# A change to a kernel

A Trainium2 kernel in raw Bass. Each change is traced through the code before it is run; then its result is given, and at the end why.

## The inputs

From the reference program:

~~~python
D_MODEL = 1024
BATCH = 1
SEQ = 512
DEPTH = 1
DEC_BATCH = 8
DEC_SEQ = 4
PAST_LEN = 2048
PAGE_SIZE = 128
POOL_WINDOWS = (2, 4, 8, 16)
N_POOL_GROUPS = len(POOL_WINDOWS)
POOL_GROUP = D_MODEL // 8
POOL_WIDTH = N_POOL_GROUPS * POOL_GROUP
POOL_BUF = max(POOL_WINDOWS) - 1
N_HEADS = 8
N_KV_HEADS = 2
HEAD_DIM = 64
GROUP = N_HEADS // N_KV_HEADS
Q_WIDTH = N_HEADS * HEAD_DIM
KV_WIDTH = N_KV_HEADS * HEAD_DIM
WINDOW = 128
ROPE_THETA = 10000.0
N_BRANCH = 2
IN_WIDTH = POOL_WIDTH + Q_WIDTH + 2 * KV_WIDTH + N_BRANCH * D_MODEL
D_FF = ((8 * D_MODEL // 3 + 127) // 128) * 128
ALPHA = (2.0 * DEPTH) ** 0.25
BETA = (8.0 * DEPTH) ** -0.25
LN_EPS = 1e-5
NEG_INF = -1e30
kernel_name = "hybrid_pool_swa_macaron_deepnorm_step"
_drawn_inputs = setup_inputs
def setup_inputs(seed: int = 0) -> dict:
    key = jax.random.key(seed)
    ks = jax.random.split(key, 32)
    f32 = jnp.float32
    wb = min(WINDOW, PAST_LEN)
    def nrm(k, shape, scale):
        return jax.random.normal(k, shape, f32) * scale
    L = DEPTH
    return {
        "x_prompt": nrm(ks[0], (BATCH, SEQ, D_MODEL), 1.0),
        "x_sample": nrm(ks[1], (DEC_BATCH, DEC_SEQ, D_MODEL), 1.0),
        "cache_pool_u": nrm(ks[2], (L, DEC_BATCH, POOL_BUF, POOL_WIDTH), 1.0),
        "cache_k_win": nrm(ks[3], (L, DEC_BATCH, wb, N_KV_HEADS, HEAD_DIM), 1.0),
        "cache_v_win": nrm(ks[4], (L, DEC_BATCH, wb, N_KV_HEADS, HEAD_DIM), 1.0),
        "w_in": nrm(ks[5], (L, D_MODEL, IN_WIDTH), D_MODEL ** -0.5),
        "pool_w_grp": nrm(ks[6], (L, N_POOL_GROUPS, POOL_GROUP, POOL_GROUP), POOL_GROUP ** -0.5),
        "pool_scale": 1.0 + nrm(ks[7], (L, POOL_WIDTH), 0.1),
        "attn_sinks": nrm(ks[8], (L, N_HEADS), 0.5),
        "w_pool_out": nrm(ks[9], (L, POOL_WIDTH, D_MODEL), POOL_WIDTH ** -0.5),
        "w_attn_out": nrm(ks[10], (L, Q_WIDTH, D_MODEL), Q_WIDTH ** -0.5),
        "w_out": nrm(ks[11], (L, D_MODEL, D_MODEL), BETA * D_MODEL ** -0.5),
        "ffn1_w1": nrm(ks[12], (L, D_MODEL, D_FF), D_MODEL ** -0.5),
        "ffn1_w3": nrm(ks[13], (L, D_MODEL, D_FF), D_MODEL ** -0.5),
        "ffn1_w2": nrm(ks[14], (L, D_FF, D_MODEL), BETA * D_FF ** -0.5),
        "ffn2_w1": nrm(ks[15], (L, D_MODEL, D_FF), D_MODEL ** -0.5),
        "ffn2_w3": nrm(ks[16], (L, D_MODEL, D_FF), D_MODEL ** -0.5),
        "ffn2_w2": nrm(ks[17], (L, D_FF, D_MODEL), BETA * D_FF ** -0.5),
        "ln1_g": 1.0 + nrm(ks[18], (L, D_MODEL), 0.02),
        "ln1_b": nrm(ks[19], (L, D_MODEL), 0.02),
        "ln2_g": 1.0 + nrm(ks[20], (L, D_MODEL), 0.02),
        "ln2_b": nrm(ks[21], (L, D_MODEL), 0.02),
        "ln3_g": 1.0 + nrm(ks[22], (L, D_MODEL), 0.02),
        "ln3_b": nrm(ks[23], (L, D_MODEL), 0.02),
    }
def setup_inputs(seed=0):
    import zlib
    import numpy as np
    out = dict(_drawn_inputs(seed))
    spreads = {}
    factors = {'attn_sinks': 48.981,
     'ln1_g': 2.865,
     'ln1_b': 2.783,
     'ln2_g': 7.78,
     'ln2_b': 16.409,
     'ln3_g': 22.589,
     'ln3_b': 23.235}
    for name, (base, spread) in spreads.items():
        noise = np.random.default_rng([zlib.crc32(name.encode()), seed]).standard_normal(out[name].shape)
        drawn = base * np.exp(spread * noise) if base else spread * noise
        out[name] = __import__('jax').numpy.asarray(drawn.astype(out[name].dtype))
    for name, factor in factors.items():
        out[name] = (out[name] * factor).astype(out[name].dtype)
    return out
~~~

## The kernel

This version passes the check below. Parts that the changes do not touch are left out, as marked.

~~~python
from contextlib import ExitStack
import numpy as np
import concourse.bass as bass
from concourse import mybir
P = 128
D = 1024
KD = D // P
SEQ = 512
DB, DS = 8, 4
NS = DB * DS
T = SEQ + NS
C = T // 2
# ... lines 13 to 17 left out
NG = len(WINDOWS)
BUF = 15
SEG = BUF + DS
LINE = BUF + SEQ + DB * SEG
H, KV, HD = 8, 2, 64
GQ = H // KV
WIN = 128
NBLK = SEQ // WIN
CTXK = DB * WIN
SKEYS = CTXK + NS
# ... lines 28 to 33 left out
SLOTS = 4
RAWS = 4
# ... lines 36 to 44 left out
F32 = mybir.dt.float32
F32R = mybir.dt.float32r
ALU = mybir.AluOpType
# ... lines 48 to 53 stand in the diff
          18: ["PV2"], 19: ["Sa"], 20.5: ["Sb"], 21: ["T3"], 22: ["PV3"], 24: ["Ta"], 25: ["Tb"], 27: ["PVs"]}
POOLED_AT = {7: (3, 2), 8: (1, 0)}
# ... lines 56 to 70 left out
def program(nc, a, out):
    ctx = ExitStack()
    with ctx:
        def sb(name, shape, dt=F32, where=None):
            return (where or ctx).enter_context(nc.sbuf_tensor(name, shape, dt))
        def sem(name):
            return ctx.enter_context(nc.semaphore(name))
        act_hi = sb("act_hi", [P, KD, T], F32R)
        act_lo = sb("act_lo", [P, KD, T], F32R)
        y = sb("y", [P, KD, T])
        ring_hi = sb("ring_hi", [P, SLOTS, KD, P], F32R)
        ring_lo = sb("ring_lo", [P, SLOTS, KD, P], F32R)
        raw = sb("raw", [P, RAWS, KD, P])
        band = sb("band", [P, 2 * WIN])
        smask = sb("smask", [P, SKEYS])
        ident = sb("ident", [P, P])
# ... lines 87 to 103 left out
        MAX, NEG_MAX, SINK, SUM, DEN, REC = range(6)
        with ExitStack() as ffn_mem:
# ... lines 106 to 108 left out
            with ExitStack() as x_mem:
                xin = sb("xin", [P, len(TOK_TILES), D], F32, x_mem)
# ... lines 111 to 142 left out
        uctx = p1[:, 0:POOLW]
        rows_u = p0[:, 0:2 * POOLW].rearrange("p (a n) -> p a n", a=2)
# ... lines 145 to 151 stand in the diff
        mixer_in = sem("mixer_in")
        hi_done = sem("hi_done")
        lo_done = sem("lo_done")
        mm_done = [sem(f"mm_done{c}") for c in range(2)]
# ... lines 156 to 173 left out
        aff_done = [sem(f"aff_done{c}") for c in range(2)]
        act_ready = [sem(f"act_ready{c}") for c in range(2)]
# ... lines 176 to 181 stand in the diff
        q_new_done = sem("q_new_done")
        z_done = sem("z_done")
# ... lines 184 to 192 left out
        side_stored = sem("side_stored")
        stored = sem("stored")
# ... lines 195 to 200 stand in the diff
                    return KD if (u - base) % (UP + DOWN) < UP else KF
            m = u - MIX_BASE
# ... lines 203 to 228 left out
        def _(sp):
            def w_tiles(w, k0, kn):
                return w[0, k0 * P:(k0 + kn) * P, :].rearrange("(k p) n -> p k n", p=P)
            def load(slot, src, kn, cols):
                first = kn // 2 if kn <= KD else KD
                sp.dma_start(raw[:, slot, 0:first, :], src[:, 0:first, cols]).then_inc(raw_in[slot], 16)
                dst = raw[:, slot, first:kn, :] if kn <= KD else ext_raw[:, slot, :, :]
                sp.dma_start(dst, src[:, first:kn, cols]).then_inc(raw_in[slot], 16)
            def raw_free(u):
                if not isinstance(u, int) or u >= RAWS:
                    sp.wait_ge(lo_done, u - (RAWS - 1))
            def ffn_loads(base, w1, w3, w2):
                w1k, w3k = w_tiles(w1, 0, KD), w_tiles(w3, 0, KD)
# ... lines 242 to 247 stand in the diff
                                 slice(c0 + n // 2 * P, c0 + (n // 2 + 1) * P))
                    with sp.Fori(1, (KF - 1) // 2) as i:
                        for n in range(4):
                            raw_free(i * 4 + (b + 2 + n))
                            load((b + 2 + n) % RAWS, (w1k, w3k)[n % 2], KD,
                                 bass.ds(i * (2 * P) + (c0 + (1 + n // 2) * P), P))
                    w2k = w_tiles(w2, half * KF, KF)
                    with sp.Fori(0, DOWN // 4) as o:
# ... lines 256 to 268 stand in the diff
            wo_k = w_tiles(a["w_out"], 0, KD)
            first_cols = [g * P for g in reversed(range(NG))] + [VOFF, KOFF]
            for m in range(MIX1):
# ... lines 272 to 275 left out
                if m < U_Q:
                    load(slot, win_k, KD, slice(first_cols[m], first_cols[m] + P))
                elif m < U_GA:
                    for kv in range(KV):
                        c0 = QOFF + kv * GQ * HD + (m - U_Q) * HD
                        sp.dma_start(raw[:, slot, :, kv * HD:(kv + 1) * HD],
                                     win_k[:, :, c0:c0 + HD]).then_inc(raw_in[slot], 16)
                elif not is_proj(m):
                    c0 = GOFF + (m >= U_GB) * D + o * P
                    load(slot, win_k, KD, slice(c0, c0 + P))
                elif m < U_GB:
                    load(slot, wpo_k, NG, slice(o * P, o * P + P))
                else:
                    for kv in range(KV):
                        src = a["w_attn_out"][0, kv * GQ * HD:(kv + 1) * GQ * HD, o * P:o * P + P]
                        sp.dma_start(raw[kv * HD:(kv + 1) * HD, slot, 0:GQ, :],
                                     src.rearrange("(j d) n -> d j n", d=HD)).then_inc(raw_in[slot], 16)
            for o in range(KD):
                raw_free(WO_BASE + o)
                load((WO_BASE + o) % RAWS, wo_k, KD, slice(o * P, o * P + P))
            ffn_loads(FFN2_BASE, a["ffn2_w1"], a["ffn2_w3"], a["ffn2_w2"])
            for i, (t0, n, _) in enumerate(TOK_TILES):
                sp.wait_ge(yout_done, i + 4)
                if i >= 3:
                    sp.wait_ge(yout_v_done, i - 2)
                dst = out["y_prompt"][0, t0:t0 + n, :] if t0 < SEQ else out["y_sample"].rearrange("b t d -> (b t) d")
                sp.dma_start(dst, xin[0:n, i, :]).then_inc(stored, 16)
            sp.wait_ge(stored, 16 * len(TOK_TILES))
# ... lines 304 to 310 stand in the diff
            pool.dma_start(p0[6 * KD:VEC_ROWS, 0:P], a["pool_scale"][0].rearrange("(g p) -> g p", p=P)) \
                .then_inc(vec_in, 16)
            loads = [(mean_w[:, :], a["c_mean"]), (band[:, :], a["c_band"]), (smask[:, :], a["c_smask"]),
                     (sinks[:, :], a["attn_sinks"][0:1, :].broadcast_to([P, H]))]
            for j in range(GQ):
                src = a["attn_sinks"][0:1, :].rearrange("a (k j) -> a j k", j=GQ)[:, j, :]
                loads.append((sinks_s[j * NS:(j + 1) * NS, :], src.broadcast_to([NS, KV])))
            assert len(loads) == CONST_DMAS
            for dst, src in loads:
                pool.dma_start(dst, src, allow_slow_non_contiguous=True).then_inc(consts_in, 16)
            def norm_sums(l, c, o):
                if 1 <= o < KD - 1:
# ... lines 323 to 325 left out
                    elif l:
# ... lines 327 to 329 left out
                    first = y[:, 0, tok(c)] if o == 1 else fsum[:, c, :]
                    pool.tensor_tensor(fsum[:, c, :], first, y[:, o, tok(c)], ALU.add).then_inc(fsum_done[c], 1)
# ... lines 332 to 341 left out
            pool.wait_ge(mm_done[0], UP)
            for name, src, n in (("k_win_sample", "cache_k_win", WIN), ("v_win_sample", "cache_v_win", WIN),
# ... lines 344 to 352 stand in the diff
            all_norm_sums(0)
            pool.wait_ge(mm_done[0], FFN_UNITS)
            pool.wait_ge(mm_done[1], FFN_UNITS)
# ... lines 356 to 367 left out
            for n, g in enumerate(reversed(range(NG))):
# ... lines 369 to 373 left out
                src = line[:, g, :]
                for i in range(g + 1):
# ... lines 376 to 379 left out
                    dst = wins[:, 2 + n if i == g else i % 2, :]
                    ins = pool.tensor_tensor(dst[:, lo:LINE], src[:, lo:LINE], src[:, lo - sh:LINE - sh], ALU.add)
                    ins.then_inc(win_done if i == g else win_step, 1)
                    steps += i < g
                    src = dst
# ... lines 385 to 401 left out
        def _(act):
            def split(u, kn, at=None):
                s, r = (u if at is None else at) % SLOTS, (u if at is None else at) % RAWS
                act.wait_ge(raw_in[r], u * (32 // RAWS) + (32 - r * (32 // RAWS)))
                if at is not None or u >= SLOTS:
                    act.wait_ge(mm_done[1], u - (SLOTS - 1))
                n = min(kn, KD)
                ins = act.activation(ring_hi[:, s, 0:n, :], raw[:, r, 0:n, :], ACT.Copy)
                if kn > KD:
                    ins = act.activation(ext_hi[:, s, :, :], ext_raw[:, r, :, :], ACT.Copy)
                ins.then_inc(hi_done, 1)
# ... lines 413 to 438 left out
            def through(u, c, func, at=None, scale=1.0):
                act.wait_ge(mm_done[c], u + 1)
# ... lines 441 to 443 left out
            def residual(u, c, n, scale):
                if n:
                    act.wait_ge(y_done[c], n)
                through(u, c, ACT.Copy, scale=scale)
            def ffn(l, base, y_n):
                for half in range(2):
                    b = base + half * (UP + DOWN)
                    def up_step(s, u, kn):
# ... lines 452 to 455 left out
                        if kn:
                            split(u + 2, kn, at=b + s + 2)
# ... lines 458 to 467 left out
                            up_step(2 + j, i * 4 + (b + 2 + j), KD)
                    for s in range(18, UP + LAG):
# ... lines 470 to 476 stand in the diff
                            residual(b + s, 0, y_n + s, 0.5)
                            if half == 1:
# ... lines 479 to 481 left out
                        if s >= LAG:
# ... lines 483 to 485 left out
                            if half == 1 and s == DOWN + 1:
                                norm_affine(l, 0)
# ... lines 488 to 510 stand in the diff
                bank = bank_of(u, c)
                if m < U_V:
                    act.wait_ge(mm_done[c], u + 1)
                    act.wait_ge(evac[c], u)
                    n = C if c == 0 else SEQ - C
                    ins = act.activation(line[:, NG - 1 - m, BUF + c * C:BUF + c * C + n], psum[:, bank, 0:n], ACT.Copy)
                    if c == 1:
                        seg = line[:, NG - 1 - m, BUF + SEQ:LINE].rearrange("p (b s) -> p b s", s=SEG)[:, :, BUF:SEG]
                        act.activation(seg, psum[:, bank, n:C].rearrange("p (b s) -> p b s", s=DS), ACT.Copy)
                        ins = act.activation(u_new[:, NG - 1 - m, :], psum[:, bank, n:C], ACT.Copy)
                    ins.then_inc(evac[c], 1)
                elif m == U_V:
                    act.wait_ge(mm_done[c], u + 1)
                    act.wait_ge(evac[c], u)
                    act.activation(vT[:, tok(c)], psum[:, bank, 0:C], ACT.Copy).then_inc(evac[c], 1)
                elif U_GA <= m < U_PA:
                    act.wait_ge(mm_done[c], u + 1)
                    act.wait_ge(evac[c], u)
                    act.activation(m1[:, m - U_GA, tok(c)], psum[:, bank, 0:C], ACT.Sigmoid).then_inc(evac[c], 1)
                elif m >= U_GB and not is_proj(m):
                    through(u, c, ACT.Sigmoid)
            def copy_out(dst, src):
                act.activation(dst, src, ACT.Copy).then_inc(att_free, 1)
# ... lines 534 to 586 left out
            for s in range(MIX1 + LAG):
# ... lines 588 to 594 left out
                if s >= LAG:
                    epilogue(s - LAG, 1)
                    split(MIX_BASE + s + 2, unit_kind(MIX_BASE + s + 2))
                beside(s)
            for s in range(KD + LAG):
# ... lines 600 to 604 left out
                if s >= LAG:
# ... lines 606 to 609 left out
                    for u in splits(WO_BASE, s, fourth=True):
                        split(u, unit_kind(u))
            ffn(2, FFN2_BASE, 3 * DOWN)
            norm_std(2, 1)
            for c in range(2):
# ... lines 615 to 621 stand in the diff
        @block.vector
        def _(dve):
            steps = [0]
            def step(ins):
                ins.then_inc(v_step, 1)
                steps[0] += 1
                dve.wait_ge(v_step, steps[0])
            def split(u, kn, at=None):
                s, r = (u if at is None else at) % SLOTS, (u if at is None else at) % RAWS
                dve.wait_ge(hi_done, u + 1)
                n = min(kn, KD)
                ins = dve.tensor_tensor(ring_lo[:, s, 0:n, :], raw[:, r, 0:n, :], ring_hi[:, s, 0:n, :], ALU.subtract)
                if kn > KD:
                    ins = dve.tensor_tensor(ext_lo[:, s, :, :], ext_raw[:, r, :, :], ext_hi[:, s, :, :], ALU.subtract)
                ins.then_inc(lo_done, 1)
            def hidden(u, c, n, f, at):
                dve.wait_ge(mm_done[c], u + 1)
# ... lines 639 to 644 left out
                hi = hid_hi[:, f, tok(c)] if isinstance(f, int) else hid_hi[:, bass.ds(f, 1), tok(c)]
                lo = hid_lo[:, f, tok(c)] if isinstance(f, int) else hid_lo[:, bass.ds(f, 1), tok(c)]
                v = tmp_v[:, c, :] if isinstance(f, int) else tmp_v[:, c:c + 1, :]
                dve.tensor_copy(hi, v).then_inc(hid_hi_done[c], 1)
                dve.wait_ge(hid_hi_done[c], n + 1)
                dve.tensor_tensor(lo, v, hi, ALU.subtract).then_inc(hid_done[c], 1)
# ... lines 651 to 671 left out
            def norm_center(l, c):
                dve.wait_ge(stats_done[c], l + 1)
                bank = stat_bank(l, c)
# ... lines 675 to 679 left out
                dve.tensor_tensor(s, psum[:, bank ^ 1, 0:C], s, ALU.subtract).then_inc(var_done[c], 1)
                for half in halves:
                    ins = dve.tensor_tensor(half, half, mean, ALU.subtract)
                ins.then_inc(center_done[c], 1)
# ... lines 684 to 686 left out
            def norm_scale(l, c):
                dve.wait_ge(center_done[c], l + 1)
                dve.wait_ge(rec_done[c], l + 1)
                if l == 2:
                    r = stat[:, c:c + 1, :].broadcast_to([P, 2, C])
                    for i in range(KD // 2):
                        pair = y[:, 2 * i:2 * i + 2, tok(c)]
                        dve.tensor_tensor(pair, pair, r, ALU.mult).then_inc(norm_done[c], 1)
                    return
                for o in range(KD + 2):
                    if o < KD:
                        dve.scalar_tensor_tensor(out=y[:, o, tok(c)], in0=y[:, o, tok(c)],
                                                 scalar=ln_gb[:, 2 * l, o:o + 1], in1=stat[:, c, :],
                                                 op0=ALU.mult, op1=ALU.mult).then_inc(norm_done[c], 1)
                    if o >= 2:
                        k = o - 2
                        dve.wait_ge(aff_done[c], KD * l + k + 1)
# ... lines 704 to 716 stand in the diff
                    def up_step(s, u, n, kn, f=None):
                        f = s // 2 if f is None else f
# ... lines 719 to 722 left out
                        if kn:
                            split(u + 2, kn, at=b + s + 2)
                    if l == 2 and half == 0:
                        norm_center(1, 1)
                        split(b + 3, KD)
# ... lines 728 to 738 left out
                    for s in range(DOWN + LAG):
# ... lines 740 to 747 left out
                        if s >= LAG:
# ... lines 749 to 752 left out
                                norm_reciprocal(l, 0)
                            if half == 1 and s == DOWN + 1:
# ... lines 755 to 764 stand in the diff
                dve.wait_ge(evac[c], u)
                dve.wait_ge(evac[1 - c], u - LAG if c == 0 else u + LAG + 1)
                x = psum[:, bank_of(u, c), 0:C]
                step(dve.tensor_tensor(tmp_v[:, c, :], x, cos_sin[:, 0, tok(c)], ALU.mult))
                half = HD // 2
                for q in range(0, P, half):
                    to = q + half if q % HD == 0 else q - half
                    ins = dve.tensor_tensor(tmp_r[to:to + half], x[q:q + half, :],
                                            cos_sin[q:q + half, 1, tok(c)], ALU.mult)
                step(ins)
                dve.tensor_tensor(dst, tmp_v[:, c, :], tmp_r, ALU.add).then_inc(evac[c], 1)
            def epilogue(m, c):
                u = MIX_BASE + m
                if m == U_K:
                    rotate(u, c, kT[:, tok(c)])
                elif U_Q <= m < U_GA:
                    rotate(u, c, qT[:, m - U_Q, tok(c)])
# ... lines 782 to 785 left out
                elif is_proj(m):
                    dve.wait_ge(mm_done[c], u + 1)
# ... lines 788 to 803 left out
            def pooled(g):
# ... lines 805 to 815 left out
                dve.scalar_tensor_tensor(out=line[:, g, tail], in0=total[:, tail], scalar=1.0 / WINDOWS[g],
                                         in1=line[:, g, tail], op0=ALU.mult, op1=ALU.subtract).then_inc(z_done, 1)
# ... lines 818 to 857 left out
            def divide(i):
# ... lines 859 to 870 left out
                ins.then_inc(prob_done, 1)
            def attended(name):
                dve.wait_ge(att_mm, written(name))
                if name == "PVs":
                    t0, n = SEQ, NS
                else:
                    t0, n = int(name[2]) * WIN, WIN
# ... lines 878 to 893 left out
            for s in range(MIX1 + LAG):
# ... lines 895 to 902 left out
                if s >= LAG:
                    epilogue(s - LAG, 1)
                    split(MIX_BASE + s + 2, unit_kind(MIX_BASE + s + 2))
                beside(s)
            for s in range(KD + LAG):
# ... lines 908 to 914 left out
                if s >= LAG:
# ... lines 916 to 921 left out
                    for u in splits(WO_BASE, s):
                        split(u, unit_kind(u))
# ... lines 924 to 926 left out
            norm_scale(2, 1)
            for o in range(LAST_AFFINE, KD):
# ... lines 929 to 935 stand in the diff
        def _(pe):
            def weights(s, k, hi):
                if k < KD:
                    return (ring_hi if hi else ring_lo)[:, s, k, :]
                return (ext_hi if hi else ext_lo)[:, s, k - KD, :]
            def part(u, c, kn, x_hi, x_lo, at=None, ready=None):
# ... lines 942 to 948 stand in the diff
                    if ready:
                        ready(k)
                    o = psum[:, bank, 0:C]
                    pe.matmul(o, weights(s, k, True), x_hi[:, k, tok(c)], start=k == 0, stop=False)
# ... lines 953 to 960 stand in the diff
                pe.matmul(psum[:, stat_bank(l, c), 0:C], mean_w[:, 0:P], fsum[:, c, :], start=True, stop=True) \
                    .then_inc(shift_mm[c], 1)
            def stats(l, c):
                bank = stat_bank(l, c)
                pe.wait_ge(shift_done[c], l + 1)
                pe.wait_ge(fsum_done[c], (KD - 2) * (l + 1))
                pe.matmul(psum[:, bank, 0:C], mean_w[:, 0:P], fsum[:, c, :], start=True, stop=False)
                pe.wait_ge(sqsum_done[c], (KD - 2) * (l + 1))
                pe.matmul(psum[:, bank ^ 1, 0:C], mean_w[:, 0:P], sq[:, 4 * c, :], start=True, stop=False)
                pe.wait_ge(y_done[c], y_before(l) + KD)
                pe.matmul(psum[:, bank, 0:C], mean_w[:, 0:P], y[:, KD - 1, tok(c)], start=False, stop=True)
                pe.wait_ge(sq_done[c], sq_op(l, KD - 1))
                pe.matmul(psum[:, bank ^ 1, 0:C], mean_w[:, 0:P], sq[:, sq_slot(c, KD - 1), :], start=False,
                          stop=True).then_inc(stats_done[c], 1)
            def ffn(l, base, act_l, hid_n):
                for half in range(2):
# ... lines 977 to 993 stand in the diff
                            s = LAG + 4 + j
                            part(i * 4 + (b + s), 0, KD, act_hi, act_lo, at=b + s)
                            part(i * 4 + (b + s - LAG), 1, KD, act_hi, act_lo, at=b + s - LAG)
# ... lines 997 to 999 left out
                    if l == 0 and half == 0:
                        pe.wait_ge(vec_in, 16 * VEC_DMAS)
                        pe.wait_ge(evac[0], b - 2)
                        pe.transpose(psum[:, VEC_BANK, 0:VEC_ROWS], vec_rows, ident[0:VEC_ROWS, 0:VEC_ROWS]) \
                            .then_inc(turn_done, 1)
                    def hid_wait(c):
                        return lambda k: pe.wait_ge(hid_done[c], hid_n + k + 1)
                    for s in range(DOWN + LAG):
                        if l == 0 and half == 0 and s == 1:
                            pe.wait_ge(vecs_done, 1)
                        if s < DOWN:
                            part(b + s, 0, KF, hid_hi, hid_lo, ready=hid_wait(0) if s == 0 else None)
                        if half == 1 and s == 2:
                            shift(l, 0)
                        if s >= LAG:
                            part(b + s - LAG, 1, KF, hid_hi, hid_lo, ready=hid_wait(1) if s == LAG else None)
                        if half == 1 and s == 2 + LAG:
                            shift(l, 1)
                        if half == 1 and s == DOWN - 1:
# ... lines 1019 to 1032 stand in the diff
                    for b in range(2):
                        pe.wait_ge(evac[b], UNITS)
                else:
                    pe.wait_ge(yout_done, 6)
                for o in range(KD):
# ... lines 1038 to 1041 left out
                    for i, (t0, n, _) in list(enumerate(TOK_TILES))[3 * c:3 * c + 3]:
                        ins = pe.transpose(psum[0:n, out_bank(i) + o // 4, (o % 4) * P:(o % 4 + 1) * P],
                                           y[:, o, t0:t0 + n], ident[:, :])
# ... lines 1045 to 1052 stand in the diff
                    pe.wait_ge(var_done[1], 1)
                elif name != ROUNDS[0]:
                    pe.wait_ge(att_free, freed_before(name))
                if name == "poolctx":
                    pe.wait_ge(evac[1], FFN_UNITS)
                    pe.wait_ge(mixer_in, 16 * MIXER_DMAS)
                    for g in range(NG):
                        ins = pe.transpose(psum[:, 4, g * P:g * P + DB * BUF], uctx[0:DB * BUF, g * P:(g + 1) * P],
                                           ident[0:DB * BUF, 0:DB * BUF])
                elif name == "kctx":
                    for b in range(DB):
                        ins = pe.transpose(psum[:, 5 + b // 4, (b % 4) * P:(b % 4 + 1) * P], kctx[b // 4][:, b % 4, :],
                                           ident[:, :])
                elif name == "uout":
                    for c in range(2):
                        pe.wait_ge(evac[c], MIX_BASE + NG)
                    for g in range(NG):
                        pe.transpose(psum[0:BUF, 4, g * P:(g + 1) * P], line[:, g, SEQ:SEQ + BUF], ident[:, :])
                        ins = pe.transpose(psum[0:NS, 5, g * P:(g + 1) * P], u_new[:, g, :], ident[:, :])
                elif name == "vkout":
# ... lines 1073 to 1078 left out
                    ins = pe.transpose(psum[0:NS, 7, 0:P], kT[:, SEQ:T], ident[:, :])
                elif name in GROUPS:
                    for i, g in enumerate(GROUPS[name]):
# ... lines 1082 to 1088 left out
                        ins = pe.matmul(psum[:, 5 + 2 * i, n:C], w, seg, start=True, stop=True)
                elif name in ("Sa", "Sb"):
# ... lines 1091 to 1093 left out
                    for kv, h in enumerate(heads):
                        ins = pe.matmul(psum[:, 4 + kv, :], q_new[h, :], kctxT[h, 512 * half:512 * half + 512],
                                        start=True, stop=True)
                    for kv, h in enumerate(heads) if half else ():
                        ins = pe.matmul(psum[:, 6 + kv, 0:NS], q_new[h, :], kT[h, SEQ:T], start=True, stop=True)
                elif name[0] == "S":
# ... lines 1100 to 1104 left out
                    for j in range(GQ):
                        at = (j % 2) * 2 * WIN
                        for kv in range(KV):
                            h = slice(kv * HD, (kv + 1) * HD)
                            ins = pe.matmul(psum[:, 4 + 2 * kv + j // 2, at + k0:at + 2 * WIN],
# ... lines 1110 to 1126 left out
                elif name == "PVs":
# ... lines 1128 to 1132 left out
                    for kv, h in enumerate(heads):
                        k0 = kv * (DB + 1) * P + CTXK
                        ins = pe.matmul(psum[h, 4, 0:P], vN[0:NS, NBLK, h], pT[0:NS, k0:k0 + P], start=False, stop=True)
                else:
                    n = int(name[2])
                    first = 1 if n == 0 else 0
                    for kt in range(first, 2):
                        for kv in range(KV):
                            h = slice(kv * HD, (kv + 1) * HD)
                            ins = pe.matmul(psum[h, 4, :], vN[:, n - 1 + kt, h],
                                            pT[:, (2 * kt + kv) * 512:(2 * kt + kv + 1) * 512], start=kt == first,
                                            stop=kt == 1)
                ins.then_inc(att_mm, 1)
            def mix_part(m, c):
                u = MIX_BASE + m
                if not is_proj(m):
                    part(u, c, KD, act_hi, act_lo, ready=act_wait(1, c) if m == 0 else None)
# ... lines 1150 to 1167 left out
            for s in range(KD + LAG):
                def m_wait(c):
                    return lambda k: pe.wait_ge(m_done[c], k + 1)
                if s < KD:
                    part(WO_BASE + s, 0, KD, m_hi, m_lo, ready=m_wait(0) if s == 0 else None)
                if s == 2:
                    shift(1, 0)
                if s >= LAG:
                    part(WO_BASE + s - LAG, 1, KD, m_hi, m_lo, ready=m_wait(1) if s == LAG else None)
# ... lines 1177 to 1180 left out
            stats(1, 1)
            ffn(2, FFN2_BASE, 2, 2 * KF)
# ... lines 1183 to 1190 stand in the diff
MIXER_DMAS = 7
VEC_DMAS = 7
VEC_ROWS = 6 * KD + NG
SIDE_STORES = 3 + 1 + DB + 2 + 2 * DB
def constants():
# ... lines 1196 to 1210 left out
    mean = np.concatenate([np.full((P, P), 1.0 / D), np.full((P, 1), EPS)], axis=1).astype(f)
    return {"c_ident": np.eye(P, dtype=f), "c_mean": mean, "c_cos_sin": cos_sin,
# ... lines 1213 to 1231 left out
~~~

## The check

Each version is built for the chip and then run in the instruction-level simulator with its race detector on. The run must end, and the outputs must be finite and agree with the reference within bounds. A version can fail by a data race, a semaphore race, a deadlock, NaN or inf, wrong values, a read of memory that it has not written, or a refusal by the build. The simulator fills memory that was never written with NaN and refuses most reads of bytes that still belong to an earlier tile.

## Change 1, to the kernel above

~~~diff
--- before.py
+++ after.py
@@ -48,6 +48,8 @@
 ACT = mybir.ActivationFunctionType
 AX = mybir.AxisListType
 U_V, U_K, U_Q, U_GA, U_PA, U_GB = 4, 5, 6, 10, 18, 26
+TURNS = [(0, 0), (1, 0), (2, None), (0, 1), (1, 1), (5, None), (3, 0), (3, 1), (4, 0), (4, 1)]
+TURNS0 = 5
 TOK_TILES = [(0, 128, 0), (128, 128, 0), (256, 16, 0), (272, 128, 1), (400, 112, 1), (512, 32, 1)]
 STAGES = {1: ["poolctx"], 1.5: ["kctx"], 6: ["uout"], 8: ["vkout"], 9: ["grp0"], 10: ["grp1"], 10.5: ["S0"],
           11.5: ["S1"], 13: ["T0"], 14: ["S2"], 14.5: ["PV0"], 15: ["T1"], 16: ["S3"], 16.5: ["PV1"], 17: ["T2"],
@@ -145,7 +147,10 @@
         psum = ctx.enter_context(nc.psum_tensor("psum", [P, 8, 512], F32))
         ident_in = sem("ident_in")
         consts_in = sem("consts_in")
-        x_in = [sem(f"x_in{i}") for i in range(len(TOK_TILES))]
+        x_in = [sem(f"x_in{i}") for i in range(len(TURNS))]
+        first_in = sem("first_in")
+        first_hi = sem("first_hi")
+        first_lo = sem("first_lo")
         raw_in = [sem(f"raw_in{i}") for i in range(RAWS)]
         vec_in = sem("vec_in")
         vecs_done = sem("vecs_done")
@@ -176,6 +181,7 @@
         turn_done = sem("turn_done")
         turn_read = sem("turn_read")
         in_hi_done = sem("in_hi_done")
+        in_lo_done = sem("in_lo_done")
         v_step = sem("v_step")
         win_step = sem("win_step")
         win_done = sem("win_done")
@@ -195,6 +201,13 @@
         block = ctx.enter_context(nc.Block())
         def tok(c):
             return slice(c * C, c * C + C)
+        def turn_view(j):
+            i, h = TURNS[j]
+            t0, n, _ = TOK_TILES[i]
+            k = slice(0, KD) if h is None else slice(h * KD // 2, (h + 1) * KD // 2)
+            bank = 3 if h is None else 4 + 2 * (i % 3) + h
+            o = k.stop - k.start
+            return (k, slice(t0, t0 + n), psum[:, bank, 0:o * n].rearrange("p (o t) -> p o t", o=o))
         def unit_kind(u):
             for base in (0, FFN2_BASE):
                 if base <= u < base + FFN_UNITS:
@@ -242,6 +255,9 @@
                 for half in range(2):
                     b, c0 = base + half * (UP + DOWN), half * KF * P
                     for n in range(6):
+                        if b + n == 3:
+                            for j in range(TURNS0, len(TURNS)):
+                                load_x(j)
                         if b + n:
                             raw_free(b + n)
                             load((b + n) % RAWS, (w1k, w3k)[n % 2], KD,
@@ -256,13 +272,21 @@
                         for n in range(4):
                             raw_free(o * 4 + (b + UP + n))
                             load((b + UP + n) % RAWS, w2k, KF, bass.ds(o * (4 * P) + n * P, P))
-            for i, (t0, n, _) in enumerate(TOK_TILES):
+            def load_x(j):
+                i, h = TURNS[j]
+                t0, n, _ = TOK_TILES[i]
+                cols = slice(0, D) if h is None else slice(h * D // 2, (h + 1) * D // 2)
                 src = a["x_prompt"][0, t0:t0 + n, :] if t0 < SEQ else a["x_sample"].rearrange("b t d -> (b t) d")
-                sp.dma_start(xin[0:n, i, :], src).then_inc(x_in[i], 16)
-                if i == 0:
-                    sp.dma_start(ident[:, :], a["c_ident"]).then_inc(ident_in, 16)
-                if i == 2:
-                    load(0, w_tiles(a["ffn1_w1"], 0, KD), KD, slice(0, P))
+                sp.dma_start(xin[0:n, i, cols], src[:, cols]).then_inc(x_in[j], 16)
+            first_w = w_tiles(a["ffn1_w1"], 0, KD)
+            sp.dma_start(ident[:, :], a["c_ident"]).then_inc(ident_in, 16)
+            for j in range(3):
+                load_x(j)
+            sp.dma_start(raw[:, 0, 0:KD // 2, :], first_w[:, 0:KD // 2, 0:P]).then_inc(first_in, 16)
+            for j in range(3, TURNS0):
+                load_x(j)
+            for k in (KD // 2, 3 * KD // 4):
+                sp.dma_start(raw[:, 0, k:k + KD // 4, :], first_w[:, k:k + KD // 4, 0:P]).then_inc(raw_in[0], 16)
             ffn_loads(0, a["ffn1_w1"], a["ffn1_w3"], a["ffn1_w2"])
             win_k = w_tiles(a["w_in"], 0, KD)
             wpo_k = w_tiles(a["w_pool_out"], 0, NG)
@@ -304,7 +328,7 @@
             sp.wait_ge(side_stored, 16 * SIDE_STORES)
         @block.gpsimd
         def _(pool):
-            pool.wait_ge(x_in[-1], 16)
+            pool.wait_ge(mm_done[0], 2)
             for i, name in enumerate(("ln1_g", "ln1_b", "ln2_g", "ln2_b", "ln3_g", "ln3_b")):
                 pool.dma_start(p0[i * KD:(i + 1) * KD, 0:P], a[name][0].rearrange("(k p) -> k p", p=P)) \
                     .then_inc(vec_in, 16)
@@ -344,9 +368,9 @@
                                  ("pool_u_sample", "cache_pool_u", BUF)):
                 pool.dma_start(out[name][0, :, 0:n - DS], a[src][0, :, DS:n]).then_inc(side_stored, 16)
             def add_bias(l):
-                pool.wait_ge(act_ready[1], KD * (l + 2))
+                pool.wait_ge(act_ready[1], KD * (l + 1))
                 for c in range(2):
-                    pool.wait_ge(act_ready[c], KD * (l + 2))
+                    pool.wait_ge(act_ready[c], KD * (l + 1))
                     for o in range(KD):
                         pool.tensor_scalar(y[:, o, tok(c)], y[:, o, tok(c)], ln_gb[:, 2 * l + 1, o:o + 1], None,
                                            ALU.add).then_inc(biased[c], 1)
@@ -470,7 +494,7 @@
                         up_step(s, b + s, unit_kind(b + s + 2))
                     b += UP
                     if l == 0 and half == 0:
-                        act.wait_ge(turn_done, len(TOK_TILES) + 1)
+                        act.wait_ge(turn_done, len(TURNS) + 1)
                         act.activation(vecs[:, :], psum[:, VEC_BANK, 0:VEC_ROWS], ACT.Copy).then_inc(vecs_done, 1)
                     for s in range(DOWN + LAG):
                         if s < DOWN:
@@ -488,23 +512,35 @@
                             for u in splits(b, s, fourth=True):
                                 split(u, unit_kind(u))
                     y_n += DOWN
-            for i, (t0, n, _) in enumerate(TOK_TILES):
-                act.wait_ge(turn_done, i + 1)
-                for h in range(2):
-                    ins = act.activation(y[:, 4 * h:4 * h + 4, t0:t0 + n],
-                                         psum[:, in_bank(i) + h, 0:4 * n].rearrange("p (o t) -> p o t", o=4), ACT.Copy)
-                ins.then_inc(turn_read, 1)
-                if i in (2, 5):
-                    act.wait_ge(turn_read, i + 1)
-                    for k in range(KD // 2):
-                        pair = slice(2 * k, 2 * k + 2)
-                        act.activation(act_hi[:, pair, tok(i // 3)], y[:, pair, tok(i // 3)], ACT.Copy) \
-                            .then_inc(in_hi_done, 1)
-                        if k == 0:
-                            split(3 * (i // 3), KD)
-                if i == 2:
-                    split(1, KD)
-                    split(2, KD)
+            def first_split(k):
+                act.activation(ring_hi[:, 0, k:k + KD // 2, :], raw[:, 0, k:k + KD // 2, :], ACT.Copy) \
+                    .then_inc(first_hi if k == 0 else hi_done, 1)
+            def turned(j):
+                k, t, src = turn_view(j)
+                act.wait_ge(turn_done, j + 1)
+                act.activation(act_hi[:, k, t], src, ACT.Copy).then_inc(in_hi_done, 1)
+            def keep(j):
+                k, t, src = turn_view(j)
+                act.activation(y[:, k, t], src, ACT.Copy).then_inc(turn_read, 1)
+            for j in range(3):
+                turned(j)
+            act.wait_ge(first_in, 16)
+            first_split(0)
+            for j in range(3, TURNS0):
+                turned(j)
+            act.wait_ge(raw_in[0], 32)
+            first_split(KD // 2)
+            split(1, KD)
+            for j in range(TURNS0):
+                keep(j)
+            split(2, KD)
+            turned(TURNS0)
+            keep(TURNS0)
+            split(3, KD)
+            for j in range(TURNS0 + 1, len(TURNS)):
+                turned(j)
+            for j in range(TURNS0 + 1, len(TURNS)):
+                keep(j)
             ffn(0, 0, 0)
             def epilogue(m, c):
                 u = MIX_BASE + m
@@ -615,7 +651,7 @@
                 if c:
                     norm_affine(2, 1)
                 for h in range(2 - c):
-                    act.wait_ge(turn_done, len(TOK_TILES) + 2 + 2 * c + h)
+                    act.wait_ge(turn_done, len(TURNS) + 2 + 2 * c + h)
                     for i, (t0, n, _) in list(enumerate(TOK_TILES))[3 * c:3 * c + 3]:
                         act.activation(xin[0:n, i, 512 * h:512 * h + 512], psum[0:n, out_bank(i) + h, :], ACT.Copy) \
                             .then_inc(yout_done, 1)
@@ -704,13 +740,14 @@
                         dve.scalar_tensor_tensor(out=act_lo[:, k, tok(c)], in0=y[:, k, tok(c)],
                                                  scalar=ln_gb[:, 2 * l + 1, k:k + 1], in1=act_hi[:, k, tok(c)],
                                                  op0=ALU.add, op1=ALU.subtract).then_inc(act_ready[c], 1)
-            def split_act(c):
-                for i in range(KD // 2):
-                    dve.wait_ge(in_hi_done, KD // 2 * c + i + 1)
-                    hi, v = act_hi[:, 2 * i:2 * i + 2, tok(c)], y[:, 2 * i:2 * i + 2, tok(c)]
-                    dve.tensor_tensor(act_lo[:, 2 * i:2 * i + 2, tok(c)], v, hi, ALU.subtract).then_inc(act_ready[c], 2)
-                    if i == 0:
-                        split(3 * c, KD)
+            def turned(j):
+                k, t, src = turn_view(j)
+                dve.wait_ge(in_hi_done, j + 1)
+                dve.tensor_tensor(act_lo[:, k, t], src, act_hi[:, k, t], ALU.subtract).then_inc(in_lo_done, 1)
+            def first_split(k):
+                dve.tensor_tensor(ring_lo[:, 0, k:k + KD // 2, :], raw[:, 0, k:k + KD // 2, :],
+                                  ring_hi[:, 0, k:k + KD // 2, :], ALU.subtract) \
+                    .then_inc(first_lo if k == 0 else lo_done, 1)
             def ffn(l, base, hid_n):
                 for half in range(2):
                     b = base + half * (UP + DOWN)
@@ -755,10 +792,20 @@
                                 norm_scale(l, 0)
                             for u in splits(b, s):
                                 split(u, unit_kind(u))
-            split_act(0)
+            for j in range(3):
+                turned(j)
+            dve.wait_ge(first_hi, 1)
+            first_split(0)
+            for j in range(3, TURNS0):
+                turned(j)
+            dve.wait_ge(hi_done, 1)
+            first_split(KD // 2)
             split(1, KD)
             split(2, KD)
-            split_act(1)
+            turned(TURNS0)
+            split(3, KD)
+            for j in range(TURNS0 + 1, len(TURNS)):
+                turned(j)
             ffn(0, 0, 0)
             def rotate(u, c, dst):
                 dve.wait_ge(mm_done[c], u + 1)
@@ -929,7 +976,7 @@
                 dve.wait_ge(norm_done[1], 2 * KD + o // 2 + 1)
                 dve.tensor_scalar(y[:, o, tok(1)], y[:, o, tok(1)], ln_gb[:, 4, o:o + 1], ln_gb[:, 5, o:o + 1],
                                   ALU.mult, ALU.add).then_inc(aff_v_done, 1)
-            dve.wait_ge(turn_done, len(TOK_TILES) + 5)
+            dve.wait_ge(turn_done, len(TURNS) + 5)
             for i, (t0, n, _) in list(enumerate(TOK_TILES))[3:6]:
                 dve.tensor_copy(xin[0:n, i, 512:1024], psum[0:n, out_bank(i) + 1, :]).then_inc(yout_v_done, 1)
         @block.tensor
@@ -942,7 +989,8 @@
                 s = (u if at is None else at) % SLOTS
                 banks = ring_of(u if at is None else at)
                 bank = bank_of(u if at is None else at, c)
-                pe.wait_ge(lo_done, u + 1)
+                if ready != first_ready:
+                    pe.wait_ge(lo_done, u + 1)
                 if at is not None or u >= banks:
                     pe.wait_ge(evac[c], u - (banks - 1))
                 for k in range(kn):
@@ -953,8 +1001,15 @@
                     pe.matmul(o, weights(s, k, True), x_lo[:, k, tok(c)], start=False, stop=False)
                     ins = pe.matmul(o, weights(s, k, False), x_hi[:, k, tok(c)], start=False, stop=k == kn - 1)
                 ins.then_inc(mm_done[c], 1)
+            def first_ready(k):
+                if k == 0:
+                    pe.wait_ge(first_lo, 1)
+                    pe.wait_ge(in_lo_done, 3)
+                if k == KD // 2:
+                    pe.wait_ge(lo_done, 1)
+                    pe.wait_ge(in_lo_done, TURNS0)
             def act_wait(l, c):
-                return lambda k: pe.wait_ge(act_ready[c], KD * l + k + 1)
+                return lambda k: pe.wait_ge(act_ready[c], KD * (l - 1) + k + 1)
             def shift(l, c):
                 pe.wait_ge(fsum_done[c], (KD - 2) * l + 1)
                 pe.wait_ge(consts_in, 16 * CONST_DMAS)
@@ -977,17 +1032,27 @@
                     b = base + half * (UP + DOWN)
                     fresh = half == 0
                     def up_static(s, c):
-                        part(b + s, c, KD, act_hi, act_lo, ready=act_wait(act_l, c) if fresh and s == 0 else None)
+                        if s or not fresh:
+                            ready = None
+                        elif l:
+                            ready = act_wait(act_l, c)
+                        else:
+                            ready = None if c else first_ready
+                        part(b + s, c, KD, act_hi, act_lo, ready=ready)
                     if l == 2 and half == 0:
                         pe.wait_ge(evac[1], b - 1)
                     up_static(0, 0)
-                    if l == 0 and half == 0:
-                        for i in range(3, len(TOK_TILES)):
-                            turn_in(i)
                     up_static(1, 0)
-                    if l == 0 and half == 0:
-                        pe.wait_ge(turn_read, len(TOK_TILES))
                     for s, c in ((2, 0), (3, 0), (0, 1), (1, 1), (4, 0), (2, 1), (5, 0), (3, 1)):
+                        if l == 0 and half == 0 and (s, c) == (3, 0):
+                            pe.wait_ge(turn_read, TURNS0)
+                            for j in range(TURNS0, len(TURNS)):
+                                turn_in(j)
+                            pe.wait_ge(turn_read, TURNS0 + 1)
+                            pe.wait_ge(in_lo_done, TURNS0 + 1)
+                        if l == 0 and half == 0 and (s, c) == (0, 1):
+                            pe.wait_ge(turn_read, len(TURNS))
+                            pe.wait_ge(in_lo_done, len(TURNS))
                         up_static(s, c)
                     with pe.Fori(0, 4) as i:
                         for j in range(4):
@@ -1019,14 +1084,13 @@
                             stats(l, 0)
                     hid_n += KF
                 stats(l, 1)
-            def turn_in(i):
-                t0, n, _ = TOK_TILES[i]
-                pe.wait_ge(x_in[i], 16)
-                if i >= 3:
-                    pe.wait_ge(turn_read, i - 2)
-                for o in range(KD):
-                    ins = pe.transpose(psum[:, in_bank(i) + o // 4, (o % 4) * n:(o % 4 + 1) * n],
-                                       xin[0:n, i, o * P:(o + 1) * P], ident[0:n, 0:n])
+            def turn_in(j):
+                i = TURNS[j][0]
+                k, t, dst = turn_view(j)
+                pe.wait_ge(x_in[j], 16)
+                for o in range(k.start, k.stop):
+                    ins = pe.transpose(dst[:, o - k.start, :], xin[0:t.stop - t.start, i, o * P:(o + 1) * P],
+                                       ident[0:t.stop - t.start, 0:t.stop - t.start])
                 ins.then_inc(turn_done, 1)
             def turn_out(c):
                 if c == 0:
@@ -1045,8 +1109,8 @@
                     if o % 4 == 3:
                         ins.then_inc(turn_done, 1)
             pe.wait_ge(ident_in, 16)
-            for i in range(3):
-                turn_in(i)
+            for j in range(TURNS0):
+                turn_in(j)
             ffn(0, 0, 0, 0)
             def attend(name):
                 if name == "kctx":
@@ -1183,8 +1247,6 @@
             turn_out(0)
             turn_out(1)
 VEC_BANK = (UP + 1) % 4
-def in_bank(i):
-    return 2 + 2 * (i % 3)
 def out_bank(i):
     return 2 * (i % 3)
 CONST_DMAS = 4 + GQ
~~~

### Trace

1. Hunks in order.
- `TURNS` (10 entries) and `TURNS0 = 5` added.
- `x_in` grows to 10; `first_in`, `first_hi`, `first_lo`, `in_lo_done` are new.
- `turn_view` picks k range, token range and PSUM bank.
- SP: input tiles 0, 1, 3 and 4 load in column halves, tiles 2 and 5 whole; turns 5 to 9 load at `b + n == 3`; weight tile 0 arrives in three DMAs.
- Pool: first wait becomes `mm_done[0] >= 2`; `add_bias` counts drop by KD.
- ACT: `turned`, `keep`, `first_split`; `turn_done` offsets use `len(TURNS)`.
- DVE: `turned` reads PSUM and writes `act_lo`; `first_split`; one offset.
- PE: `first_ready`, `act_wait` shifted by KD, turns placed among static units, new `turn_in`; `in_bank` removed.

2. Banks. Turns 0 to 4 are (0,0), (1,0), (2,None), (0,1), (1,1): banks 4, 6, 3, 5, 7. Turns 5 to 9 are (5,None), (3,0), (3,1), (4,0), (4,1): banks 3, 4, 5, 6, 7. Widths are 4*128 = 512, 8*16 = 128, 8*32 = 256 and 4*112 = 448 fp32. Each fits one 512-fp32 bank, and no two live turns share one.

3. Weight tile 0. `first_in` gets 16 for k 0..3. The two quarter DMAs (k 4..5 and 6..7) give `raw_in[0]` 32. Does the count for unit 4 still hold? With RAWS = 4, unit 0 needs 32 and unit 4 needs 4*8+32 = 64, two more DMAs at 16. The first half no longer counts there, but the second half was cut in two, so the total agrees. `act.wait_ge(raw_in[0], 32)` needs both quarters complete.

4. Split order. ACT `first_split(0)` raises `first_hi`; `first_split(4)` raises `hi_done` to 1. DVE waits for each. Its second part raises `lo_done` to 1, and unit 1 still waits `hi_done >= 2`. SP reuses raw slot 0 for unit 4 at `lo_done >= 1`. DVE's queue is strict FIFO by the Trainium skill's "TensorE: Matmul & The Clock Gate", and its first part has had ACT's first part behind it, so both halves are read.

5. First matmul unit. `part` skips `lo_done` only for `first_ready`, passed only for (0,0) with l = 0. At k = 0 it waits `first_lo >= 1` and `in_lo_done >= 3`: turns 0, 1, 2 cover tokens 0..271 for k 0..3. At k = 4 it waits `lo_done >= 1` and `in_lo_done >= 5`: turns 3 and 4 cover k 4..7. `act_hi` follows, since DVE's `turned(j)` waits `in_hi_done >= j + 1`. `first_ready` is defined after `part`, before any call. Nothing is read unwritten.

6. PE continues with (1,0), (2,0). In ffn, the wait `evac[0], b - 2` = 20 before use of bank 3 fits c = 0 units in banks u % 4; `bank_of` itself is left out. The old order also used units (0,0) and (1,0) beside banks 2..7. (2,0) then takes bank 2, free of turns now. Before (3,0), PE waits `turn_read >= 5`, so ACT has finished `turned` and `keep` 0..4; DVE's five reads closed at `in_lo_done >= 5` in step 5. Turns 5..9 may overwrite banks 3..7.

7. Unit (3,0) may overwrite bank 3 after `turn_read >= 6` and `in_lo_done >= 6`. Turn 5 is `keep(5)` and DVE `turned(5)`, so bank 3 is free. Before (0,1), both counts reach 10, which frees banks 4..7 and completes act tokens 272..543. (0,1) has `ready = None` and waits `lo_done >= 1`.

8. Cycle? ACT: turned 0..2, first part, turned 3..4, second part, split 1, keep 0..4, split 2, turned 5, keep 5, split 3, turned 6..9, keep 6..9. DVE follows the same sequence without keeps. PE (1,0) needs lo_done 2, (2,0) needs 3; both come before `turned(5)` on ACT and DVE. Turns 5..9 need only keep 0..4 and x DMAs, and SP issues those before any raw wait, as units below RAWS skip it. (3,0) needs lo_done 4 from split 3, after `keep(5)`. No cycle.

9. Same-bank reads. ACT raises `in_hi_done` to 6 and at once runs `keep(5)` on bank 3, while DVE `turned(5)` reads bank 3. Is anything ordering these? No. Unit (2,0) required DVE split 2, so DVE stands ready; the overlap is likely. "PSUM — Partial Sum Buffer" in the Trainium skill lists ScalarE read with VectorE read on one bank and quadrant as a collision. Turns 6..9 and 0..4 have the same absence of order, with more distance. Both are reads of the same unchanged bytes: as a memory race there is no writer, while on silicon it is a real hazard. Whether the checker counts a read against a read is not settled by the printed lines. This stays open.

10. `y`. It is written by `keep`, no longer before `act_hi`. The first residual users sit behind down-unit `mm_done`, and PE waited `turn_read >= 10` before (0,1), whose increments precede those. ACT's own reads, in `norm_affine`, wait for DVE's `norm_done`, which comes after those users. Ordered.

11. `xin` lives longer. Could ffn buffers sharing its bytes be written early? The allocations are left out. ACT and DVE enter `ffn(0,...)` only after `turned(9)`, which needs `turn_done >= 10`, so every transpose is complete. Pool alone writes `p0` from `mm_done[0] >= 2`; before the change it wrote `p0` once `x_in[-1]` arrived, unordered with PE's reads of `xin`, so a `p0` over `xin` would already have been a race. That closes it.

12. `act_ready`. `split_act` gave 8 per c. It is gone, so norm l gives KD*(l+1) in total. `act_wait(1)` becomes k+1, `act_wait(2)` becomes 8+k+1, and `add_bias(l)` becomes KD*(l+1). All agree. ffn at l = 0 no longer calls `act_wait`.

13. `turn_done`. 10 turns, vec transpose 11, output halves 12..15. ACT waits 10+2+2c+h: 12, 13 for c = 0 and 14 for c = 1; DVE waits 15. VEC wait 11. Agree.

14. Operands. `turned` on DVE has one PSUM input and one SBUF input, both [P, o, n] from partition 0. PE output is fp32 in PSUM, sources are [n, 128] with an n by n identity. For the 32-token tile, k runs 0..7 into 256 columns. ACT copies PSUM fp32 to F32R. Each is legal. Eight added semaphores (4 in `x_in`, 4 named) are small beside the 256 on the core, of which some are reserved.

15. Weighing. Values, counts, reuse and progress close. The riskiest new access is DVE's read of a turn bank beside ACT `keep`; against PE's overwrite it is closed by `pe.wait_ge(in_lo_done, ...)` with `pe.wait_ge(turn_read, ...)`. Against each other the two reads are unordered, a collision on silicon, and the one way left to B. With no writer involved, a pass is the more likely forecast, with B as the main alternative.

Verdict before the run: it passes the check (chance of passing: 66 in 100).

### Result

The version failed with a data race.

~~~text
PsumBankConflict: PSUM bank conflict (core 0): Activation READ(psum) and the earlier DVE READ(psum) both use PSUM bank 4, partitions 0-31, and nothing orders them: the earlier instruction is DVE instruction #1 and engine Activation is only synchronized with DVE instructions through #0.
Prior Instruction I-2549 : DVE TensorTensor wait:S[in_hi_done]>=1 out=[dt.float32r@act_lo_set:[[4352, 128], [544, 4], [1, 128]]] in=[dt.float32@psum_set+2048:[[4096, 128], [1, 512]], dt.float32r@act_hi_set:[[4352, 128], [544, 4], [1, 128]]] op=AluOpType.subtract  update:S[in_lo_done]++1
Current Instruction I-1096 : ACT Activation out=[dt.float32@y_set:[[4352, 128], [544, 4], [1, 128]]] in=[dt.float32@psum_set+2048:[[4096, 128], [1, 512]], 0, 1, 0] func=ActivationFunctionType.Copy  update:S[turn_read]++1
~~~

## Trying a fix

Step 9 found it. The Activation READ is `keep(0)`, updating `turn_read`; the earlier DVE READ, #1, is `turned(0)`, updating `in_lo_done`, on bank 4. ACT is synchronized only through DVE #0. `keep` must wait for `in_lo_done` at `j + 1`, covering every turn.

~~~diff
--- before.py
+++ after.py
@@ -522,4 +522,5 @@
             def keep(j):
                 k, t, src = turn_view(j)
+                act.wait_ge(in_lo_done, j + 1)
                 act.activation(y[:, k, t], src, ACT.Copy).then_inc(turn_read, 1)
             for j in range(3):
~~~

Each DVE read of a turn bank now precedes ACT's second read of it; `in_hi_done` already orders the first. No cycle appears: `turned(4)` needs only ACT work before `keep(0)`, `turned(5)` needs splits 1 and 2, and `turned(6)` needs split 3, all issued earlier. PE's reuse waits are unchanged. The main risk is a second fault hidden behind this early one, likely in code left out. Chance of passing: 84 in 100.

The patched version passed the check.

The pass confirms that the new wait is enough for the check and that the check found no second fault behind this one; the patched version was not run on a chip. It cures the fault, since each `keep(j)` now waits for the DVE read of its bank. It gives up the overlap of those two reads, and the work that ACT issues after a keep waits too: `split(2, KD)` stands behind keeps 0 to 4 and `split(3, KD)` behind `keep(TURNS0)`. One wait for `TURNS0` before the first loop of keeps would be coarser there, and would leave keeps 5 to 9 unordered.

## Why change 1 failed

The rule: two engines that access one PSUM bank and quadrant must be ordered, even read against read. It comes from "PSUM — Partial Sum Buffer" in the Trainium skill. Before the change DVE's `split_act` took its operand from `y`, so ACT alone read the input banks.

That page measured such colliding readers: status 1004 and mostly wrong data. For turn 0 an overlap is doubtful, since weight work stands between. For turn 5 it is likely.

The trace in hindsight. Step 9 found the missing edge and cited the right page, then left it open: "Whether the checker counts a read against a read is not settled by the printed lines." Step 15 weighed it away with "With no writer involved". The cited page counts reads against reads, and the run reported the pair as a failure, so the warning decided the case.

Step 9 led with turn 5, where overlap is likeliest. The check needs no overlap, only a missing order, so it stopped at the first such pair, turn 0, which step 9 had named as less pressing.

Steps 6 and 7 checked PE's overwrite against each reader, and those waits hold. The semaphore totals in steps 3, 12, 13 and 14 hold too. The patched version left them as they were.

To carry over. When a change makes a second engine read a PSUM bank directly instead of an SBUF copy, look for an order between that read and every access by another engine to the same bank and quadrant, reads against reads included.
